# A change to a kernel

A Trainium2 kernel in raw Bass. Each change is traced through the code before it is run; then its result is given, and at the end why.

## The inputs

From the reference program:

~~~python
D_MODEL = 1024
BATCH = 1
SEQ = 256
DEPTH = 2
GRID_W = 64
CTX_LEN = 256
N_BRANCH = 4
WA = 256
CONF_K = 31
NA_HEADS = 4
NA_HEAD_DIM = 64
WB = NA_HEADS * NA_HEAD_DIM
NA_WIN_ROWS = 8
NA_WIN_COLS = 16
ATTN_SCALE = NA_HEAD_DIM ** -0.5
WC = 256
SC_K = 3
WD = 256
HY_ORDER = 2
HY_SHORT_K = 3
HY_PE_BANDS = 16
HY_PE_DIM = 1 + 2 * HY_PE_BANDS
HY_FILT_HID = 64
HY_FAST_DECAY = 0.3
HY_SLOW_DECAY = 1.5
HY_DECAY_TARGET = 1e-2
D_FF = 2816
N_MOD = 9
LN_EPS = 1e-5
ALPHA = (2 * DEPTH) ** 0.25
BETA = (8 * DEPTH) ** -0.25
OFF_A = 0
OFF_Q = OFF_A + 2 * WA
OFF_K = OFF_Q + WB
OFF_V = OFF_K + WB
OFF_SB = OFF_V + WB
OFF_SC = OFF_SB + WC
OFF_SX = OFF_SC + WC
OFF_HV = OFF_SX + WC
OFF_G = OFF_HV + (1 + HY_ORDER) * WD
P_IN = OFF_G + N_BRANCH * D_MODEL
kernel_name = 'hybrid_conv_na_hyena_diffusion_block'
~~~

The reference program's inputs, by name, type and shape:

~~~text
x: float32 [1, 256, 1024]
c: float32 [1, 1024]
ctx: float32 [1, 256, 1024]
c_ctx: float32 [1024]
w_mod: float32 [2, 1024, 9216]
b_mod: float32 [2, 9216]
post_ln_g: float32 [2, 3, 1024]
post_ln_b: float32 [2, 3, 1024]
ffn_w_in: float32 [2, 2, 1024, 5632]
ffn_w_out: float32 [2, 2, 2816, 1024]
w_in: float32 [2, 1024, 6912]
b_in: float32 [2, 6912]
conf_dw_w: float32 [2, 31, 256]
conf_dw_b: float32 [2, 256]
conf_ln_g: float32 [2, 256]
conf_ln_b: float32 [2, 256]
conf_w_proj: float32 [2, 256, 1024]
na_rpb: float32 [2, 4, 15, 31]
na_w_proj: float32 [2, 256, 1024]
sc_conv_w: float32 [2, 3, 256]
sc_w_proj: float32 [2, 256, 1024]
hy_sconv_w: float32 [2, 3, 768]
hy_sconv_b: float32 [2, 768]
hy_w1: float32 [2, 33, 64]
hy_b1: float32 [2, 64]
hy_w2: float32 [2, 64, 64]
hy_b2: float32 [2, 64]
hy_freq: float32 [2, 2, 64]
hy_w3: float32 [2, 64, 1024]
hy_bias: float32 [2, 2, 256]
hy_w_proj: float32 [2, 256, 1024]
w_out: float32 [2, 1024, 1024]
b_out: float32 [2, 1024]
~~~

## The kernel

This version passes the check below. Parts that the changes do not touch are left out, as marked.

~~~python
import math
from contextlib import ExitStack
import numpy as np
import concourse.bass as bass
from concourse import mybir
F32 = mybir.dt.float32
F32R = mybir.dt.float32r
ACT = mybir.ActivationFunctionType
ALU = mybir.AluOpType
AX = mybir.AxisListType
P = 128
D = 1024
KD = D // P
SEQ = 256
TOK = 2 * SEQ
DEPTH = 2
D_FF = 2816
JF = D_FF // P
CHUNKS = (8, 8, 6)
N_MOD = 9
MODT = N_MOD * KD
# ... lines 22 to 28 left out
GRID_W = 64
# ... lines 30 to 36 left out
LN_EPS = 1e-5
ALPHA = (2 * DEPTH) ** 0.25
# ... lines 39 to 44 left out
M_G = 22
VROW = {"b_mod": (0, 0), "b_in": (0, 72),
# ... lines 47 to 50 left out
WIN_ORDER = (0, 1, 2, 3, 16, 17, 18, 19, 20, 21, 4, 5, 6, 7, 8, 9, 10, 11, 12, 13, 14, 15)
N_WIN = len(WIN_ORDER)
# ... lines 53 to 58 left out
    at, modq, proj = {}, {}, set()
# ... lines 60 to 81 left out
AT, MODQ, PROJ, UNITS = plan()
# ... lines 83 to 95 left out
def modbase(f, kind, c):
    n = MOD_FIRST // 4
    for ff in range(N_SUB):
        for cc, j in enumerate(CHUNKS):
            if (ff, "in", cc) == (f, kind, c):
                return n
            n += (j // 2) if MOD_IN[ff][cc] else 0
            if (ff, "out", cc) == (f, kind, c):
                return n
            n += 2 if MOD_OUT[ff][cc] else 0
def win_tokens(l, m):
    return TOK if l < DEPTH - 1 or 6 <= m < 10 else SEQ
def build(nc, a, out):
    ctx = ExitStack()
    with ctx:
        def sb(name, shape, dt=F32):
            return ctx.enter_context(nc.sbuf_tensor(name, shape, dt))
        def sem(name):
            return ctx.enter_context(nc.semaphore(name))
        X = sb("X", [P, KD, TOK])
        Y = sb("Y", [P, KD, TOK])
        Hh = sb("Hh", [P, KD, TOK], F32R)
        Hl = sb("Hl", [P, KD, TOK], F32R)
# ... lines 119 to 136 left out
        bmod2 = sb("bmod2", [P, DEPTH * MODT, 2])
        modv = sb("modv", [P, DEPTH * MODT, 2])
        S4 = sb("S4", [P, KD, 4], F32R)
        modrow = sb("modrow", [4, 4, P])
        sel = sb("sel", [4, 2])
# ... lines 142 to 151 stand in the diff
        acc2 = E[:, 4608:5120]
        Yf = Y[:].rearrange("p k t -> p (k t)")
        qk = Wk[:, 0:2048].rearrange("p (i t) -> p i t", i=4)
        vtok = Wk[:, 2048:3072].rearrange("p (i c) -> p i c", i=4)
# ... lines 156 to 161 left out
        cpad = E[:, 0:1144].rearrange("p (i s t) -> p i s t", i=2, s=2)
        cacc = E[:, 1144:2168].rearrange("p (i t) -> p i t", i=2)
        scpad = E[:, 2168:3200].rearrange("p (i s t) -> p i s t", i=2, s=2)
        sbb = E[:, 3200:4224].rearrange("p (i t) -> p i t", i=2)
        tmpa = E[:, 4224:5248].rearrange("p (i t) -> p i t", i=2)
        cmean, cvar, crstd, cnmr = (E[:, 2168 + 512 * i:2680 + 512 * i] for i in range(4))
        csq = tmpa
        sbuf_s = [E[:, 512 * i:512 * i + 512] for i in range(2)]
        sbuf_p = [E[:, 1024 + 512 * i:1536 + 512 * i] for i in range(2)]
        sbuf_pT = [E[:, 2048 + 512 * i:2560 + 512 * i].rearrange("p (k q) -> p k q", k=4) for i in range(2)]
        obuf = E[:, 3072:4096].rearrange("p (i t) -> p i t", i=2)
        hprod = [E[:, 4096 + 512 * i:4608 + 512 * i] for i in range(2)]
# ... lines 174 to 193 left out
        ident, invD, invB, ones = (mats[:, i, :] for i in range(4))
        bank = [ctx.enter_context(nc.psum_tensor(f"bank{i}", [P, 512], F32)) for i in range(8)]
# ... lines 196 to 215 left out
        x_turned = sem("x_turned")
        x_tile = sem("x_tile")
        sq_tile = sem("sq_tile")
        acc_step = sem("acc_step")
# ... lines 220 to 229 stand in the diff
        mcol_mm = sem("mcol_mm")
        mod_done = sem("mod_done")
        silu_done = sem("silu_done")
        prod_done = sem("prod_done")
        u_hi = sem("u_hi")
        u_lo = sem("u_lo")
        out_evac = sem("out_evac")
        resid = sem("resid")
# ... lines 238 to 286 left out
        NB0 = len([1 for s in range(2) for h in range(HEADS) for q in range(2)])
        def lnt(n):
            return TOK if n <= 8 else SEQ
# ... lines 290 to 297 stand in the diff
        NHT = 18
        NST = 2 + 6 + 2
        NCV = 8
# ... lines 301 to 308 left out
        def _(sp):
            def unit(u, k, it, per, srcs):
                sp.wait_ge(lo_done, FREE_LO + 2 * (u - 1) + it * (2 * per))
                sp.nop(nofuse=True)
                for lo, n, src in srcs:
                    sp.dma_start(raw[u % 2][:, lo:lo + n, :], src).then_inc(w_landed[u % 2], 16)
# ... lines 315 to 320 left out
            def rows(w, c0):
                return w.rearrange("(k p) n -> p k n", p=P)[:, :, bass.ds(c0, P)]
# ... lines 323 to 336 left out
            def ffn(f):
                l, s = f // 2, f % 2
                if f in (1, 2):
                    sp.wait_ge(unit_done, AT["wout", 0])
                j0 = 0
                for c, n in enumerate(CHUNKS):
                    u0, q0 = AT["in", f, c], MODQ["in", f, c]
                    body = body_in(MOD_IN[f][c])
                    with sp.Fori(0, n // 2) as it:
                        for kind, x, i in body:
                            if kind == "m":
                                mod_unit(q0, it, 4, x)
                            else:
                                src = rows(a["ffn_w_in"][l, s],
                                           (D_FF if kind == "g" else 0) + (j0 + x) * P + it * 2 * P)
                                unit(u0 + i, KD, it, 4, [(0, KD, src)])
                    u0, q0 = AT["out", f, c], MODQ["out", f, c]
                    body = body_out(MOD_OUT[f][c])
                    with sp.Fori(0, 2) as it:
                        for kind, x, i in body:
                            if kind == "m":
                                mod_unit(q0, it, 2, x)
                            else:
                                w = a["ffn_w_out"][l, s, j0 * P:(j0 + n) * P, :]
# ... lines 361 to 366 stand in the diff
                    for h in range(HEADS):
                        off = ((l * HEADS + h) * RPB_R + WIN_ROWS - 1 - r) * RPB_C + WIN_COLS - 1 - (GRID_W - 1)
                        src = bass.AP(tensor=rpb.tensor, offset=rpb.offset + off,
# ... lines 370 to 378 stand in the diff
                        for i, b in enumerate((0, 1, None, 2, 3)):
                            if b is None:
                                srcs = [(2 * n, BT, rows(a[w][l], d * P + it * 2 * P)) for n, w in
                                        enumerate(("conf_w_proj", "na_w_proj", "sc_w_proj", "hy_w_proj"))]
                            else:
                                srcs = [(0, KD, rows(a["w_in"][l], (M_G + KD * b + d) * P + it * 2 * P))]
                            unit(u0 + 5 * d + i, KD, it, 10, srcs)
                u0 = AT["wout", l]
                with sp.Fori(0, KD // 4) as it:
                    for i in range(4):
                        unit(u0 + i, KD, it, 4, [(0, KD, rows(a["w_out"][l], i * P + it * 4 * P))])
# ... lines 390 to 398 left out
        def _(pool):
            pool.memset(Wk[:, 0:1024], 0.0).then_inc(zero_done, 1)
            pool.wait_ge(zero_done, 1)
            def vload(l, name, src):
                g, r = VROW[name]
                n, w = src.shape
                pool.dma_start(vrow[r:r + n, l, g, 0:w], src).then_inc(s_const, 16)
# ... lines 406 to 413 left out
            for l in range(DEPTH):
# ... lines 415 to 428 left out
                vload(l, "hy_b2", a["hy_b2"][l:l + 1])
                vload(l, "hy_f", a["hy_freq"][l])
                pool.dma_start(fw1[:, l, :], a["hy_w1"][l]).then_inc(s_const, 16)
# ... lines 432 to 442 stand in the diff
                        if k == 0:
                            pool.tensor_copy(acc1[:, 0:T], X[:, k, 0:T]).then_inc(acc_step, 1)
                        else:
                            pool.wait_ge(acc_step, base - 1)
                            pool.tensor_tensor(acc1[:, 0:T], acc1[:, 0:T], X[:, k, 0:T],
                                               ALU.add).then_inc(acc_step, 1)
# ... lines 449 to 458 stand in the diff
                pool.wait_ge(s_rtab, 16 * 16 * (l + 1))
                pool.wait_ge(t_sub, 8 * (6 * l + 2) + KD)
                k = 8 * l
                for q in range(2):
                    for half in range(2):
                        rows = slice(GRID_W * half, GRID_W * half + GRID_W)
                        v = rtab[rows, q, :, :, 0:GRID_W - WIN_COLS].rearrange("p h r c -> p (h r) c")
# ... lines 466 to 470 left out
                        v = rtab[rows, q, :, :, WIN_COLS:GRID_W].rearrange("p h r c -> p (h r) c")
                        pool.affine_select(out=v, in_=v, compare_op=ALU.is_ge, fill=MASKED,
                                           base=GRID_W - 1 + WIN_COLS // 2 - 1 - WIN_COLS,
                                           pattern=[[0, HEADS * ROWS], [-1, GRID_W - WIN_COLS]],
                                           channel_multiplier=-1).then_inc(r_mask, 1)
# ... lines 476 to 488 stand in the diff
            for l in range(DEPTH):
                for sub in range(3):
                    n = 6 * l + 2 * sub + 1
                    sum_sq(n, True)
                    if n < NLN - 1:
# ... lines 494 to 498 left out
        def _(act):
            def hi(u, it=0, per=0):
# ... lines 501 to 504 left out
                for h in range(2):
                    k = slice(h * KD // 2, (h + 1) * KD // 2)
                    nc.scalar.activation(wh[u % 2][:, k, :], raw[u % 2][:, k, :], ACT.Copy).then_inc(hi_done, 1)
# ... lines 508 to 510 left out
            def mhi(q, it=0, step=0):
# ... lines 512 to 514 left out
                nc.scalar.activation(mwh[q % 2], mraw[:, q % 2, :, :], ACT.Copy).then_inc(mhi_done, 1)
            def rows_out(q, n_prev, it, step, nm):
                act.wait_ge(munit_done, q + 1 + it * step)
                act.wait_ge(mcol_mm, n_prev + it)
                nc.scalar.activation(modrow[:, 0:nm, :],
                                     bank[6][0:4, 0:nm * P].rearrange("p (i c) -> p i c", i=nm),
                                     ACT.Copy).then_inc(mrow_done, 1)
# ... lines 522 to 524 left out
            for s in range(2):
                nc.scalar.activation(S4[:, :, 2 * s], cs[:, 8 * s:8 * s + 8], ACT.Copy).then_inc(s4hi, 1)
# ... lines 527 to 529 left out
            for l in range(DEPTH):
                nc.scalar.activation(vec[:, l, :, :], bank[l][:, 0:NG * P].rearrange("p (g c) -> p g c", g=NG),
                                     ACT.Copy).then_inc(cols_done, 1)
# ... lines 533 to 535 left out
            nc.scalar.activation(modrow[:, 0:4, :], bank[6][0:4, :].rearrange("p (i c) -> p i c", i=4),
                                 ACT.Copy).then_inc(mrow_done, 1)
            for k in range(KD):
                act.wait_ge(x_turned, k + 1)
                nc.scalar.activation(X[:, k, :], bank[4 + k % 2][:], ACT.Copy, scale=ALPHA).then_inc(x_tile, 1)
                act.wait_ge(x_tile, k + 1)
                if k >= 2:
                    act.wait_ge(acc_step, k - 1)
                nc.scalar.activation(sq[k % 2][:], X[:, k, :], ACT.Square).then_inc(sq_tile, 1)
            with act.Fori(0, MOD_FIRST // 4 - 1) as it:
                for i in range(4):
                    mhi(6 + i, it, 4)
                rows_out(7, 1, it, 4, 4)
# ... lines 549 to 598 stand in the diff
                if x == nm - 1:
                    rows_out(q + x, nbody, it, step, nm)
            def hidden(f, c, x, u, it):
                T = ffn_tok(f)
                J = f * JF + sum(CHUNKS[:c]) + x
                nc.scalar.activation(tt[x][:, 0:T], bank[2 * x + 1][:, 0:T], ACT.Silu).then_inc(silu_done, 1)
                act.wait_ge(prod_done, FREE + J + 1 + it * 2)
                nc.scalar.activation(Uh[:, bass.ds(it * 2 + x, 1), 0:T].rearrange("p o t -> p (o t)"),
                                     sq[x][:, 0:T], ACT.Copy).then_inc(u_hi, 1)
            def tail(n, m):
                T = lnt(n)
                act.wait_ge(resid, 8 * (n // 2) + m + 1)
                if m >= 2:
                    act.wait_ge(acc_step, n_acc + 2 * (m - 1))
                nc.scalar.activation(sq[m % 2][:, 0:T], X[:, m, 0:T], ACT.Square).then_inc(sq_tile, 1)
            def ffn(f):
                l, s = f // 2, f % 2
                n = 6 * l + (1 if s == 0 else 5)
                for c, nj in enumerate(CHUNKS):
                    u0, q0, nm = AT["in", f, c], MODQ["in", f, c], MOD_IN[f][c]
                    nb_ = modbase(f, "in", c)
# ... lines 620 to 654 left out
            def filters():
                act.wait_ge(acc_step, KD)
                for l in range(DEPTH):
# ... lines 658 to 666 left out
                    nc.scalar.activation(fn, fn, ACT.Sqrt).then_inc(f_a, 1)
            def branch_hi(l, b, src, S):
                nc.scalar.activation(Bh[:, b, :, 0:S * SEQ], src[:, :, 0:S * SEQ], ACT.Copy).then_inc(b_hi, 1)
            def mixer(l):
                S = streams(l)
                T = S * SEQ
                u0 = AT["win", l]
                for i, m in enumerate(WIN_ORDER):
# ... lines 675 to 678 left out
                    src = bank[i % 4]
# ... lines 680 to 703 left out
                    nc.scalar.activation(o, v, f, bias=b).then_inc(win_evac, 1)
# ... lines 705 to 721 left out
                for i in range(BT):
                    act.wait_ge(c_v, 8 * l + 6 + 2 * i)
                    nc.scalar.activation(cacc[:, i, 0:T], cacc[:, i, 0:T], ACT.Silu, bias=col(l, "conf_be", i),
                                         scale=col(l, "conf_g", i)).then_inc(c_silu, 1)
# ... lines 726 to 731 left out
                for n in range(nb + 3):
                    if n < nb:
# ... lines 734 to 737 left out
                        nc.scalar.activation(sbuf_p[n % 2][:, 0:K], sbuf_s[n % 2][:, 0:K], ACT.Exp,
                                             bias=nmax[:, n % 2:n % 2 + 1],
# ... lines 740 to 750 left out
                    if 0 <= m < nb:
# ... lines 752 to 754 left out
                        nc.scalar.activation(obuf[rr, h // 2, s * SEQ + q * P:s * SEQ + (q + 1) * P],
                                             bank[7 - 4 * (m % 2)][rr, 0:P], ACT.Identity,
                                             bias=col(l, "b_in", 8 + h // 2, rr)).then_inc(at_oc, 1)
# ... lines 758 to 767 left out
                with act.Fori(0, KD // 2) as it:
                    for d in range(2):
                        for i, b in enumerate((0, 1, None, 2, 3)):
# ... lines 771 to 776 left out
                            nc.scalar.activation(
                                tt[b % 2][:, 0:T], bank[4 + b][:, 0:T], ACT.Sigmoid,
                                bias=vec[:, l, 0, bass.ds(it * 2 + VROW["b_in"][1] + M_G + KD * b + d, 1)])\
# ... lines 780 to 806 left out
            for i in range(4):
                act.wait_ge(o_turn, i + 1)
                nc.scalar.activation(xrow[:, i // 2, (i % 2) * 512:(i % 2 + 1) * 512], bank[4 + i][:],
                                     ACT.Copy).then_inc(o_copy, 1)
        @block.vector
        def _(dve):
            V = nc.vector
            def lo(u, it=0, per=0):
                for h in range(2):
                    k = slice(h * KD // 2, (h + 1) * KD // 2)
                    dve.wait_ge(hi_done, 2 * u + 1 + h + it * (2 * per))
                    V.tensor_tensor(wl[u % 2][:, k, :], raw[u % 2][:, k, :], wh[u % 2][:, k, :].bitcast(F32),
                                    ALU.subtract).then_inc(lo_done, 1)
            def mlo(q, it=0, step=0):
                dve.wait_ge(mhi_done, q + 1 + it * step)
                V.tensor_tensor(mwl[q % 2], mraw[:, q % 2, :, :], mwh[q % 2].bitcast(F32),
                                ALU.subtract).then_inc(mlo_done, 1)
# ... lines 824 to 826 left out
            def mod_cols(q0, it, step, nbody, nm):
                dve.wait_ge(mcol_mm, nbody + 1 + it)
                V.tensor_tensor(modv[:, bass.ds(it * step + q0, nm), :],
                                bank[7][:, 0:2 * nm].rearrange("p (i s) -> p i s", s=2),
                                bmod2[:, bass.ds(it * step + q0, nm), :], ALU.add).then_inc(mod_done, 1)
# ... lines 832 to 838 left out
            for s in range(2):
                V.tensor_tensor(S4[:, :, 2 * s + 1], cs[:, 8 * s:8 * s + 8], S4[:, :, 2 * s].bitcast(F32),
                                ALU.subtract).then_inc(s4lo, 1)
# ... lines 842 to 845 left out
            for l in range(DEPTH):
                for s in range(2):
                    V.tensor_copy(bmod2[:, l * MODT:(l + 1) * MODT, s], vec[:, l, 0, 0:MODT]).then_inc(cols_fix, 1)
                    nfix += 1
            dve.wait_ge(cols_fix, nfix)
            for l in range(DEPTH):
                v = bmod2[:, l * MODT:(l + 1) * MODT, :].rearrange("p (i k) s -> p i (k s)", i=3)
                V.tensor_scalar(v[:, :, 16:32], v[:, :, 16:32], 1.0, None, ALU.add).then_inc(cols_fix, 1)
                for r in (0, 24):
                    w = vec[:, l, 1, r:r + (24 if l < DEPTH - 1 else 16)]
                    V.tensor_scalar(w, w, ALPHA, None, ALU.mult).then_inc(cols_fix, 1)
# ... lines 857 to 867 left out
            def filters():
                for l in range(DEPTH):
                    B = FV * l
                    def sine_arg(i):
# ... lines 872 to 875 left out
                        V.tensor_scalar(farg, bank[i][0:FH, 0:SEQ], b, fr, ALU.add, ALU.mult).then_inc(f_v, 1)
                        dve.wait_ge(f_v, c + 1)
                        V.tensor_scalar(fk, farg, 1.0 / TWO_PI, ROUND, ALU.mult, ALU.add).then_inc(f_v, 1)
                        dve.wait_ge(f_v, c + 2)
                        V.tensor_scalar(fk, fk, ROUND, -PI_HI, ALU.subtract, ALU.mult).then_inc(f_v, 1)
                        dve.wait_ge(f_v, c + 3)
                        V.tensor_tensor(farg, farg, fk, ALU.add).then_inc(f_v, 1)
                        dve.wait_ge(f_v, c + 4)
                        V.scalar_tensor_tensor(out=farg, in0=fk, scalar=PI_LO / PI_HI, in1=farg, op0=ALU.mult,
                                               op1=ALU.add).then_inc(f_v, 1)
# ... lines 886 to 890 left out
                    for t in range(2):
                        for o in range(ORDER):
                            dve.wait_ge(f_mm, FM * l + 2 + 2 * t + o + 1)
                            dve.wait_ge(f_v, c)
                            V.tensor_tensor(filt[:, o, :, :], bank[2 + o][:].rearrange("p (r c) -> p r c", r=2),
                                            decay[:, t, :, :], ALU.mult).then_inc(f_v, 1)
                            c += 1
                            dve.wait_ge(f_v, c)
                            V.tensor_tensor(hp[:, t, o, :], filt[:, o, 0, :], filt[:, o, 1, :],
                                            ALU.add).then_inc(f_v, 1)
                            V.tensor_tensor(hm[:, t, o, :], filt[:, o, 0, :], filt[:, o, 1, :],
                                            ALU.subtract).then_inc(f_v, 1)
                            c += 2
                    dve.wait_ge(f_mm, FM * l + 7)
                    V.tensor_scalar(fn, bank[4][:], 0.5, 1e-6, ALU.mult, ALU.add).then_inc(f_v, 1)
                    dve.wait_ge(f_a, 5 * (l + 1))
                    V.reciprocal(fn, fn).then_inc(f_v, 1)
                    dve.wait_ge(f_v, B + 2 * FS + 14)
                    for r in range(2):
                        for f in range(2):
                            dve.wait_ge(f_mm, FM * l + 8 + 2 * r + f)
# ... lines 912 to 950 stand in the diff
                dve.wait_ge(silu_done, J + 1 + it * 2)
                V.tensor_tensor(sq[x][:, 0:T], tt[x][:, 0:T], bank[2 * x][:, 0:T],
                                ALU.mult).then_inc(prod_done, 1)
                dve.wait_ge(u_hi, J + 1 + it * 2)
                V.tensor_tensor(Ul[:, bass.ds(it * 2 + x, 1), 0:T].rearrange("p o t -> p (o t)"),
                                sq[x][:, 0:T],
                                Uh[:, bass.ds(it * 2 + x, 1), 0:T].rearrange("p o t -> p (o t)").bitcast(F32),
                                ALU.subtract).then_inc(u_lo, 1)
            def partial(f, c, x, u, it):
                T = ffn_tok(f)
                dve.wait_ge(unit_done, u + 1 + it * 4)
                y = Y[:, bass.ds(it * 4 + x, 1), 0:T].rearrange("p o t -> p (o t)")
                if c == 0:
                    V.tensor_copy(y, bank[4 + x % 2][:, 0:T]).then_inc(out_evac, 1)
                else:
                    V.tensor_tensor(y, bank[4 + x % 2][:, 0:T], y, ALU.add).then_inc(out_evac, 1)
# ... lines 967 to 969 left out
            def tail(n, m, u, y):
                T = lnt(n)
                l = n // 6
                dve.wait_ge(unit_done, u + 1)
                if y is None:
                    V.tensor_scalar(tt[m % 2][:, 0:T], bank[4 + m % 2][:, 0:T], col(l, "b_out", m), None,
                                    ALU.add).then_inc(out_evac, 1)
                else:
                    V.tensor_tensor(tt[m % 2][:, 0:T], bank[4 + m % 2][:, 0:T], y, ALU.add).then_inc(out_evac, 1)
# ... lines 979 to 983 left out
                i.then_inc(resid, 1)
            def set_gate(n, mod_bodies):
                l, sub = n // 6, (n % 6) // 2
                q = l * MODT + 24 * sub + 16
                dve.wait_ge(mod_done, mod_bodies)
                if n > 1:
                    dve.wait_ge(resid, 8 * (n // 2))
                V.tensor_scalar(gate[:], modv[:, q:q + 8, :], 1.0 if sub == 1 else 0.5, None,
                                ALU.mult).then_inc(gate_rdy, 1)
# ... lines 993 to 1039 left out
            def mixer(l):
                S = streams(l)
# ... lines 1042 to 1045 left out
                dve.wait_ge(h_lo, 24 * l + 16)
# ... lines 1047 to 1050 left out
                def conf_tap(j):
                    nonlocal ct
                    for i in range(BT):
                        src = cpad[:, i, 0:S, j:j + SEQ]
# ... lines 1055 to 1064 left out
                def hy_short(i):
# ... lines 1066 to 1068 left out
                    for j in range(3):
                        src = hvpad[:, i, 0:S, j:j + SEQ]
# ... lines 1071 to 1106 left out
                for j in range(3):
                    for i in range(BT):
                        dst = tmpa[:, i, 0:T].rearrange("p (s t) -> p s t", s=S)
                        src = scpad[:, i, 0:S, j:j + SEQ]
# ... lines 1111 to 1213 left out
                with dve.Fori(0, KD // 2) as it:
                    for d in range(2):
                        base = mix_at(l, d)
                        for i, b in enumerate((0, 1, None, 2, 3)):
                            u = u0 + 5 * d + i
                            nxt(u, it, 10)
                            for b in {2: (0, 1), 3: (2,), 4: (3,)}.get(i, ()):
# ... lines 1221 to 1227 left out
                                V.tensor_tensor(acc2[:, 0:T], tt[b % 2][:, 0:T], bank[b][:, 0:T],
                                                ALU.mult).then_inc(mix_step, 1)
                                dve.wait_ge(mix_step, base + 2 * b + it * 14)
                                V.tensor_tensor(acc1[:, 0:T], acc1[:, 0:T], acc2[:, 0:T],
                                                ALU.add).then_inc(mix_step, 1)
                        dve.wait_ge(m_hi, 8 * l + d + 1 + it * 2)
                        V.tensor_tensor(Ul[:, bass.ds(it * 2 + d, 1), 0:T].rearrange("p o t -> p (o t)"),
                                        acc1[:, 0:T],
                                        Uh[:, bass.ds(it * 2 + d, 1), 0:T].rearrange("p o t -> p (o t)").bitcast(F32),
                                        ALU.subtract).then_inc(m_lo, 1)
# ... lines 1238 to 1261 left out
        def _(pe):
            T_ = nc.tensor
# ... lines 1264 to 1277 left out
            def mod_turn(nbody, nm, it=0):
                pe.wait_ge(mrow_done, nbody + 1 + it)
                if nbody:
                    pe.wait_ge(mod_done, nbody + it)
# ... lines 1282 to 1285 left out
            T_.transpose(bank[2][:, 0:16], crow, ident[0:16, 0:16]).then_inc(turned, 1)
# ... lines 1287 to 1296 left out
            for k in range(KD):
                if k >= 2:
                    pe.wait_ge(x_tile, k - 1)
# ... lines 1300 to 1307 left out
            def filters():
                for l in range(DEPTH):
# ... lines 1310 to 1312 left out
                    T_.matmul(bank[0][0:FH, 0:SEQ], fw1[:, l, :], zT, start=True, stop=True).then_inc(f_mm, 1)
                    pe.wait_ge(f_a, 5 * l + 1)
                    T_.matmul(bank[1][0:FH, 0:SEQ], fw2[:, l, :], fh, start=True, stop=True).then_inc(f_mm, 1)
                    pe.wait_ge(f_a, 5 * l + 2)
                    for t in range(2):
                        for o in range(ORDER):
                            if t:
                                pe.wait_ge(f_v, FV * l + 2 * FS + 3 * o + 1)
                            T_.matmul(bank[2 + o][:], fh[:, t * P:(t + 1) * P], fw3[:, l, o * 512:(o + 1) * 512],
                                      start=True, stop=True).then_inc(f_mm, 1)
                    pe.wait_ge(f_a, 5 * l + 4)
                    for i in range(4):
                        m = T_.matmul(bank[4][:], ones, hsq[:, i // 2, i % 2, :], start=(i == 0), stop=(i == 3))
                    m.then_inc(f_mm, 1)
                    for r, h in ((0, hp), (1, hm)):
                        for f in range(2):
                            for t in range(2):
                                m = T_.matmul(bank[2 * r + f][:], dft[:, r, t, f * P:(f + 1) * P],
# ... lines 1331 to 1352 stand in the diff
                n = 6 * l + (0 if s == 0 else 4)
                for c, nj in enumerate(CHUNKS):
                    J0 = f * JF + sum(CHUNKS[:c])
                    u0, q0, nm = AT["in", f, c], MODQ["in", f, c], MOD_IN[f][c]
                    body = body_in(nm)
                    nb_ = modbase(f, "in", c)
                    with pe.Fori(0, nj // 2) as it:
                        first_main = True
                        for kind, x, i in body:
# ... lines 1362 to 1365 left out
                            if kind == "a":
                                pe.wait_ge(prod_done, FREE + J0 + x - 1 + it * 2)
                            o = bank[2 * x + (kind == "g")][:, 0:T]
                            for k in range(KD):
                                split_in(u, k, it, 4)
                                if c == 0 and first_main:
                                    pe.wait_ge(h_lo, 4 * n + k + 1)
                                m = split3(o, k, u % 2, Hh[:, k, 0:T], Hl[:, k, 0:T], k == 0, k == KD - 1)
                            first_main = False
                            m.then_inc(unit_done, 1)
                        if nm:
                            mod_turn(nb_, nm, it)
# ... lines 1378 to 1384 stand in the diff
                            u = u0 + i
                            if kind == "m":
                                mod_unit(q0 + x, x, it, 2)
                                continue
# ... lines 1389 to 1394 stand in the diff
                        if nm:
                            mod_turn(nb_, nm, it)
            def n_evac_pe(f, c):
                return 56 * (f // 2) + (32 if f % 2 else 0) + 8 * c
            def mixer(l):
                S = streams(l)
                T = S * SEQ
                n = 6 * l + 2
                u0 = AT["win", l]
                nw = N_WIN * l
                for i, m in enumerate(WIN_ORDER):
# ... lines 1406 to 1409 left out
                    if 8 <= m < 10:
                        split_in(u, KD // 2)
                        for t in range(4):
                            o = bank[i % 4][:, t * P:(t + 1) * P]
                            tk = slice(t * P, (t + 1) * P)
# ... lines 1415 to 1418 left out
                    else:
                        for k in range(KD):
                            split_in(u, k)
                            if i == 0:
                                pe.wait_ge(h_lo, 4 * n + k + 1)
# ... lines 1424 to 1434 left out
                pe.wait_ge(win_evac, N_WIN * (l + 1))
# ... lines 1436 to 1450 left out
                for n_ in range(nb + 3):
                    if n_ < nb:
# ... lines 1453 to 1461 left out
                        T_.matmul(bank[4 + n_ % 2][:, 0:K], qs, ks, start=True, stop=True).then_inc(at_s, 1)
# ... lines 1463 to 1605 left out
~~~

## The check

Each version is built for the chip and then run in the instruction-level simulator with its race detector on. The run must end, and the outputs must be finite and agree with the reference within bounds. A version can fail by a data race, a semaphore race, a deadlock, NaN or inf, wrong values, a read of memory that it has not written, or a refusal by the build. The simulator fills memory that was never written with NaN and refuses most reads of bytes that still belong to an earlier tile.

## Change 1, to the kernel above

~~~diff
--- before.py
+++ after.py
@@ -142,10 +142,10 @@
         gate = sb("gate", [P, KD, 2])
         small = sb("small", [P, 64])
         E = sb("E", [P, 5248])
-        mean = E[:, 0:512]
-        var = E[:, 512:1024]
-        rstd = E[:, 1024:1536]
-        nmr = E[:, 1536:2048]
+        var = E[:, 0:P]
+        rstd = E[:, P:2 * P]
+        nmr = E[:, 2 * P:3 * P]
+        nmr_all = E[:, 1536:2048]
         tt = [E[:, 2048:2560], E[:, 2560:3072]]
         sq = [E[:, 3072:3584], E[:, 3584:4096]]
         acc1 = E[:, 4096:4608]
@@ -220,10 +220,13 @@
         stat_mm = sem("stat_mm")
         stat_cp = sem("stat_cp")
         stat_v = sem("stat_v")
+        stat_all = sem("stat_all")
+        nmr_cp = sem("nmr_cp")
         stat_sd = sem("stat_sd")
         t_mul = sem("t_mul")
         t_sub = sem("t_sub")
         h_full = sem("h_full")
+        h_fullv = sem("h_fullv")
         h_hi = sem("h_hi")
         h_lo = sem("h_lo")
         mrow_done = sem("mrow_done")
@@ -290,8 +293,13 @@
         def ffn_tok(f):
             return TOK if f < 3 else SEQ
         NLN = 6 * DEPTH
+        V_TILES = (2, 5)
         def hfull_at(n, k):
-            return sum(8 * (lnt(x) // SEQ) for x in range(0, n, 2)) + (k + 1) * (lnt(n) // SEQ)
+            return sum((KD - len(V_TILES)) * (lnt(x) // SEQ) for x in range(0, n, 2)) + \
+                sum(lnt(n) // SEQ for x in range(k + 1) if x not in V_TILES)
+        KSUM = KD - 2
+        def acc_at(i):
+            return KD + i * (2 * KD + KSUM)
         FS = 6
         FV = 2 * FS + 12 + 2 + 4
         FM = 2 + 4 + 1 + 4
@@ -361,6 +369,10 @@
                                 unit(u0 + i, n, it, 4, [(0, n, rows(w, x * P + it * 4 * P))])
                     j0 += n
             def mixer(l):
+                def win_units(first, last):
+                    for i in range(first, last):
+                        unit(AT["win", l] + i, KD, 0, 0, [(0, KD, rows(a["w_in"][l], WIN_ORDER[i] * P))])
+                win_units(0, 2)
                 sp.wait_ge(unit_done, AT["win", l])
                 rpb = a["na_rpb"]
                 for r in range(ROWS):
@@ -370,9 +382,7 @@
                                       ap=[[1, GRID_W], [RPB_C, ROWS], [1, GRID_W]])
                         sp.dma_start(rtab[GRID_W * (r % 2):GRID_W * (r % 2 + 1), r // 2, h, :, :],
                                      src).then_inc(s_rtab, 16)
-                u0 = AT["win", l]
-                for i, m in enumerate(WIN_ORDER):
-                    unit(u0 + i, KD, 0, 0, [(0, KD, rows(a["w_in"][l], m * P))])
+                win_units(2, N_WIN)
                 u0 = AT["gate", l]
                 with sp.Fori(0, KD // 2) as it:
                     for d in range(2):
@@ -432,11 +442,11 @@
                 pool.dma_start(fw2[:, l, :], a["hy_w2"][l]).then_inc(s_const, 16)
                 pool.dma_start(fw3[:, l, :], a["hy_w3"][l]).then_inc(s_const, 16)
             n_acc = 0
-            n_sub = 0
             def sum_sq(n, with_x):
                 nonlocal n_acc
                 T = lnt(n)
-                for k in range(KD):
+                for k in range(KD if with_x or n == 0 else KSUM):
+                    src = sq[k % 2] if with_x or n == 0 else Y[:, k, :]
                     base = n_acc
                     if with_x:
                         pool.wait_ge(resid, 8 * (n // 2) + k + 1)
@@ -449,10 +459,10 @@
                         n_acc += 1
                     pool.wait_ge(sq_tile, 8 * n + k + 1)
                     if k == 0:
-                        pool.tensor_copy(acc2[:, 0:T], sq[k % 2][:, 0:T]).then_inc(acc_step, 1)
+                        pool.tensor_copy(acc2[:, 0:T], src[:, 0:T]).then_inc(acc_step, 1)
                     else:
                         pool.wait_ge(acc_step, base)
-                        pool.tensor_tensor(acc2[:, 0:T], acc2[:, 0:T], sq[k % 2][:, 0:T],
+                        pool.tensor_tensor(acc2[:, 0:T], acc2[:, 0:T], src[:, 0:T],
                                            ALU.add).then_inc(acc_step, 1)
                     n_acc += 1
             def masks(l):
@@ -476,13 +486,11 @@
                         k += 2
                         pool.wait_ge(r_mask, k)
             def apply_mod(n):
-                nonlocal n_sub
                 T = lnt(n)
-                pool.wait_ge(stat_v, 4 * n + 4)
+                pool.wait_ge(nmr_cp, n // 2 + 1)
                 for k in range(KD):
-                    n_sub += 1
                     pool.wait_ge(t_mul, 8 * n + k + 1)
-                    pool.tensor_tensor(tt[k % 2][:, 0:T], tt[k % 2][:, 0:T], nmr[:, 0:T],
+                    pool.tensor_tensor(Y[:, k, 0:T], Y[:, k, 0:T], nmr_all[:, 0:T],
                                        ALU.subtract).then_inc(t_sub, 1)
             sum_sq(0, False)
             apply_mod(0)
@@ -549,50 +557,46 @@
             hi(0)
             hi(1)
             n_x = KD
-            n_h = 0
             n_acc = KD
             def stats(n):
                 T = lnt(n)
+                rows = slice(0, T // 4)
                 act.wait_ge(stat_mm, 2 * n + 1)
-                nc.scalar.activation(mean[:, 0:T], bank[0][:, 0:T], ACT.Copy).then_inc(stat_cp, 1)
-                nc.scalar.activation(var[:, 0:T], bank[0][:, 0:T], ACT.Square).then_inc(stat_cp, 1)
+                nc.scalar.activation(var[rows], bank[0][rows, 0:P], ACT.Square).then_inc(stat_cp, 1)
                 act.wait_ge(stat_v, 4 * n + 2)
-                nc.scalar.activation(var[:, 0:T], var[:, 0:T], ACT.Sqrt).then_inc(stat_sd, 1)
+                nc.scalar.activation(var[rows], var[rows], ACT.Sqrt).then_inc(stat_sd, 1)
+                if n % 2 == 0:
+                    act.wait_ge(stat_all, 2 * n + 2)
+                    nc.scalar.activation(nmr_all[:, 0:T], bank[3][:, 0:T], ACT.Copy).then_inc(nmr_cp, 1)
             def apply_post(n):
                 nonlocal n_x, n_acc
                 T, l, i = lnt(n), n // 6, (n % 6) // 2
-                last = n == NLN - 1
-                n_acc += 2 * KD
                 for k in range(KD):
                     act.wait_ge(t_sub, 8 * n + k + 1)
-                    nc.scalar.activation(X[:, k, 0:T], tt[k % 2][:, 0:T], ACT.Identity,
+                    nc.scalar.activation(X[:, k, 0:T], Y[:, k, 0:T], ACT.Identity,
                                          bias=col(l, "ln_b", 8 * i + k), scale=col(l, "ln_g", 8 * i + k))\
                         .then_inc(x_tile, 1)
                     n_x += 1
-                    if not last:
-                        T2 = lnt(n + 1)
+                    if n < NLN - 1:
                         act.wait_ge(x_tile, n_x)
-                        act.wait_ge(acc_step, n_acc if k < 2 else n_acc + k - 1)
-                        nc.scalar.activation(sq[k % 2][:, 0:T2], X[:, k, 0:T2], ACT.Square).then_inc(sq_tile, 1)
-                if not last:
-                    n_acc += KD
+                        nc.scalar.activation(Y[:, k, 0:T], X[:, k, 0:T], ACT.Square).then_inc(sq_tile, 1)
+                n_acc += 2 * KD + KSUM
             def apply_mod(n):
-                nonlocal n_h
                 T, l, i = lnt(n), n // 6, (n % 6) // 2
                 act.wait_ge(mod_done, modbase((0, 1, 1, 2, 3, 3)[n // 2], "in", 0))
                 for k in range(KD):
-                    act.wait_ge(t_sub, 8 * n + k + 1)
-                    if k >= 2:
-                        act.wait_ge(h_lo, n_h - 1)
-                    for s in range(T // SEQ):
-                        t = slice(s * SEQ, (s + 1) * SEQ)
-                        q = l * MODT + 24 * i + k
-                        nc.scalar.activation(sq[k % 2][:, t], tt[k % 2][:, t], ACT.Identity,
-                                             bias=modv[:, q, s:s + 1], scale=modv[:, q + 8, s:s + 1])\
-                            .then_inc(h_full, 1)
-                    n_h += 1
-                    act.wait_ge(h_full, hfull_at(n, k))
-                    nc.scalar.activation(Hh[:, k, 0:T], sq[k % 2][:, 0:T], ACT.Copy).then_inc(h_hi, 1)
+                    if k in V_TILES:
+                        act.wait_ge(h_fullv, len(V_TILES) * (n // 2) + V_TILES.index(k) + 1)
+                    else:
+                        act.wait_ge(t_sub, 8 * n + k + 1)
+                        for s in range(T // SEQ):
+                            t = slice(s * SEQ, (s + 1) * SEQ)
+                            q = l * MODT + 24 * i + k
+                            nc.scalar.activation(Y[:, k, t], Y[:, k, t], ACT.Identity,
+                                                 bias=modv[:, q, s:s + 1], scale=modv[:, q + 8, s:s + 1])\
+                                .then_inc(h_full, 1)
+                        act.wait_ge(h_full, hfull_at(n, k))
+                    nc.scalar.activation(Hh[:, k, 0:T], Y[:, k, 0:T], ACT.Copy).then_inc(h_hi, 1)
             def mod_step(q, it, step, x, nbody, nm, ahead):
                 if ahead:
                     mhi(q + x + 2, it, step)
@@ -912,39 +916,53 @@
                             V.tensor_tensor(spec[:, l, r, f, :, :].rearrange("p o c -> p (o c)"),
                                             bank[2 * r + f][:], fn, ALU.mult).then_inc(f_v, 1)
             def stats(n):
-                T = lnt(n)
+                rows = slice(0, lnt(n) // 4)
                 eps = LN_EPS if n % 2 else LN_EPS * ALPHA * ALPHA
                 dve.wait_ge(stat_mm, 2 * n + 2)
-                dve.wait_ge(stat_cp, 2 * n + 2)
-                V.tensor_tensor(var[:, 0:T], bank[1][:, 0:T], var[:, 0:T], ALU.subtract).then_inc(stat_v, 1)
+                dve.wait_ge(stat_cp, n + 1)
+                V.tensor_tensor(var[rows], bank[1][rows, 0:P], var[rows], ALU.subtract).then_inc(stat_v, 1)
                 dve.wait_ge(stat_v, 4 * n + 1)
-                V.tensor_scalar(var[:, 0:T], var[:, 0:T], 0.0, eps, ALU.max, ALU.add).then_inc(stat_v, 1)
+                V.tensor_scalar(var[rows], var[rows], 0.0, eps, ALU.max, ALU.add).then_inc(stat_v, 1)
                 dve.wait_ge(stat_sd, n + 1)
-                V.reciprocal(rstd[:, 0:T], var[:, 0:T]).then_inc(stat_v, 1)
+                V.reciprocal(rstd[rows], var[rows]).then_inc(stat_v, 1)
                 dve.wait_ge(stat_v, 4 * n + 3)
-                V.tensor_tensor(nmr[:, 0:T], mean[:, 0:T], rstd[:, 0:T], ALU.mult).then_inc(stat_v, 1)
+                V.tensor_tensor(nmr[rows], bank[0][rows, 0:P], rstd[rows], ALU.mult).then_inc(stat_v, 1)
+            def times_rstd(n, k):
+                T = lnt(n)
+                V.tensor_tensor(Y[:, k, 0:T], X[:, k, 0:T], bank[2][:, 0:T], ALU.mult).then_inc(t_mul, 1)
             def apply_post(n):
                 T = lnt(n)
-                dve.wait_ge(stat_v, 4 * n + 4)
+                dve.wait_ge(stat_all, 2 * n + 1)
+                times_rstd(n, 0)
+                dve.wait_ge(stat_all, 2 * n + 2)
                 for k in range(KD):
-                    if k >= 2:
-                        dve.wait_ge(x_tile, 8 * ((n + 1) // 2) + k - 1)
-                    V.tensor_tensor(tt[k % 2][:, 0:T], X[:, k, 0:T], rstd[:, 0:T], ALU.mult).then_inc(t_mul, 1)
+                    if k + 1 < KD:
+                        times_rstd(n, k + 1)
                     dve.wait_ge(t_mul, 8 * n + k + 1)
-                    V.tensor_tensor(tt[k % 2][:, 0:T], tt[k % 2][:, 0:T], nmr[:, 0:T],
+                    V.tensor_tensor(Y[:, k, 0:T], Y[:, k, 0:T], bank[3][:, 0:T],
                                     ALU.subtract).then_inc(t_sub, 1)
             def apply_mod(n):
-                T = lnt(n)
+                T, l, i = lnt(n), n // 6, (n % 6) // 2
                 def low(k):
                     dve.wait_ge(h_hi, 4 * n + k + 1)
-                    V.tensor_tensor(Hl[:, k, 0:T], sq[k % 2][:, 0:T], Hh[:, k, 0:T].bitcast(F32),
+                    V.tensor_tensor(Hl[:, k, 0:T], Y[:, k, 0:T], Hh[:, k, 0:T].bitcast(F32),
                                     ALU.subtract).then_inc(h_lo, 1)
+                dve.wait_ge(stat_all, 2 * n + 1)
+                dve.wait_ge(mod_done, modbase((0, 1, 1, 2, 3, 3)[n // 2], "in", 0))
                 for k in range(KD):
-                    if k >= 2:
-                        low(k - 2)
-                    V.tensor_tensor(tt[k % 2][:, 0:T], X[:, k, 0:T], rstd[:, 0:T], ALU.mult).then_inc(t_mul, 1)
-                low(KD - 2)
-                low(KD - 1)
+                    times_rstd(n, k)
+                    if k >= 3:
+                        low(k - 3)
+                    if k - 1 in V_TILES:
+                        dve.wait_ge(t_sub, 8 * n + k)
+                        for s in range(T // SEQ):
+                            t = slice(s * SEQ, (s + 1) * SEQ)
+                            q = l * MODT + 24 * i + k - 1
+                            h = V.tensor_scalar(Y[:, k - 1, t], Y[:, k - 1, t], modv[:, q + 8, s:s + 1],
+                                                modv[:, q, s:s + 1], ALU.mult, ALU.add)
+                        h.then_inc(h_fullv, 1)
+                for k in range(KD - 3, KD):
+                    low(k)
             def hidden(f, c, x, it):
                 T = ffn_tok(f)
                 J = f * JF + sum(CHUNKS[:c]) + x
@@ -1331,22 +1349,41 @@
                                               h[:, t, :, :].rearrange("p o c -> p (o c)"),
                                               start=(t == 0), stop=(t == 1))
                             m.then_inc(f_mm, 1)
+            def mean_of(b, x, T, first, last):
+                for j in range(T // P):
+                    m = T_.matmul(bank[b][32 * j:32 * j + 32, 0:P], invD[:, 0:32], x[:, j * P:(j + 1) * P],
+                                  start=first, stop=last)
+                return m
+            def to_all(n):
+                T = lnt(n)
+                for i, v in enumerate((rstd, nmr)):
+                    pe.wait_ge(stat_v, 4 * n + 3 + i)
+                    for j in range(T // P):
+                        m = T_.matmul(bank[2 + i][:, j * P:(j + 1) * P], ones[32 * j:32 * j + 1, :],
+                                      v[32 * j:32 * j + 1, :], start=True, stop=True)
+                    m.then_inc(stat_all, 1)
             def stats_direct(n):
                 T = lnt(n)
                 if n == 0:
                     pe.wait_ge(f_v, FV * DEPTH)
                 for k in range(KD):
                     pe.wait_ge(x_tile, 8 * (n // 2) + k + 1)
-                    m = T_.matmul(bank[0][:, 0:T], invD, X[:, k, 0:T], start=(k == 0), stop=(k == KD - 1))
+                    m = mean_of(0, X[:, k, :], T, k == 0, k == KD - 1)
                 m.then_inc(stat_mm, 1)
-                pe.wait_ge(acc_step, 24 * (n // 2) + 8)
-                T_.matmul(bank[1][:, 0:T], invD, acc2[:, 0:T], start=True, stop=True).then_inc(stat_mm, 1)
+                if n:
+                    for k in range(KSUM, KD):
+                        pe.wait_ge(sq_tile, 8 * n + k + 1)
+                        mean_of(1, Y[:, k, :], T, k == KSUM, False)
+                pe.wait_ge(acc_step, acc_at(n // 2))
+                mean_of(1, acc2, T, n == 0, True).then_inc(stat_mm, 1)
+                to_all(n)
             def stats_sums(n):
                 T = lnt(n)
-                pe.wait_ge(acc_step, 24 * (n // 2) + 8 + 15)
-                T_.matmul(bank[0][:, 0:T], invD, acc1[:, 0:T], start=True, stop=True).then_inc(stat_mm, 1)
-                pe.wait_ge(acc_step, 24 * (n // 2) + 8 + 16)
-                T_.matmul(bank[1][:, 0:T], invD, acc2[:, 0:T], start=True, stop=True).then_inc(stat_mm, 1)
+                pe.wait_ge(acc_step, acc_at(n // 2) + 2 * KD - 1)
+                mean_of(0, acc1, T, True, True).then_inc(stat_mm, 1)
+                pe.wait_ge(acc_step, acc_at(n // 2) + 2 * KD)
+                mean_of(1, acc2, T, True, True).then_inc(stat_mm, 1)
+                to_all(n)
             def ffn(f):
                 T = ffn_tok(f)
                 l, s = f // 2, f % 2
@@ -1378,7 +1415,6 @@
                     u0, q0, nm = AT["out", f, c], MODQ["out", f, c], MOD_OUT[f][c]
                     body = body_out(nm)
                     nb_ = modbase(f, "out", c)
-                    pe.wait_ge(u_lo, J0 + nj)
                     ev = n_evac_pe(f, c)
                     with pe.Fori(0, 2) as it:
                         for kind, x, i in body:
@@ -1389,6 +1425,8 @@
                             pe.wait_ge(out_evac, FREE + ev + x - 1 + it * 4)
                             for k in range(nj):
                                 split_in(u, k, it, 4)
+                                if x == 0:
+                                    pe.wait_ge(u_lo, J0 + k + 1)
                                 m = split3(bank[4 + x % 2][:, 0:T], k, u % 2, Uh[:, k, 0:T], Ul[:, k, 0:T],
                                            k == 0, k == nj - 1)
                             m.then_inc(unit_done, 1)
~~~

### Trace

**Step 1. The hunks in order.**
- Buffers: `mean` goes. `var`, `rstd` and `nmr` shrink to 128 columns at E 0, 128 and 256. `nmr_all` takes E 1536:2048.
- Semaphores `stat_all`, `nmr_cp` and `h_fullv` are added.
- `hfull_at` skips `V_TILES` (2, 5). `KSUM` = 6 and `acc_at` are new.
- SP: the first two win units are loaded before the `unit_done` wait and the rtab DMAs.
- Pool: `sum_sq` takes squares from Y for even n > 0, six tiles only. `apply_mod` works on Y with `nmr_all`.
- ACT: statistics on `rows`, a copy of bank 3, and squares and modulation in Y.
- DVE: statistics on `rows`, operands from banks 2 and 3, modulation of tiles 2 and 5, and `low` three tiles behind.
- PE: `mean_of` (32-row outputs), `to_all` (K=1 broadcast into banks 2 and 3), new sums, and `u_lo` waited per k.

**Step 2. `mean_of`.** The output is `bank[b][32 * j:32 * j + 32, 0:P]` and the weights are `invD[:, 0:32]`. T=512 gives j=0..3 and 128 rows; T=256 gives j=0,1 and 64 rows. `rows = slice(0, T // 4)` gives 128 and 64, so no unwritten row is read. Is accumulation broken by interleaving j? The PSUM page of the Trainium skill clears has_written per bank and written quadrant; each j is its own quadrant, so groups stay separate. For n=2 on bank 1, k=6 starts, k=7 adds, and `mean_of(1, acc2, T, n == 0, True)` adds with start False. For n=0 acc2 starts alone. The sum is complete.

**Step 3. `to_all`.** `ones[32 * j:32 * j + 1, :]` against `v[32 * j:32 * j + 1, :]` gives K=1, M=128, N=128 at columns jP of bank 2 or 3. Row 32j holds token block j, so every partition receives the right statistic. Each start clears the bank's bits but no data, and nothing accumulates afterwards.

Do the four row tiles collide? The tensor-engine page lets tiles of different row groups run concurrently, and the PSUM page says TensorE writes from different row tiles to one bank and quadrant need software ordering. Here j=0..3 use four row groups and write all quadrants of one bank with no wait between them. That is a real hazard on silicon. The columns are disjoint and all four sit on one queue, so an address-based race check sees no overlap. Whether the simulator models this collision is not shown. It stays open as a risk. Start partition 96 for operand and output is among those the page lists.

**Step 4. Banks 2 and 3 against other users.** Before n=0, `pe.wait_ge(f_v, FV * DEPTH)` ends the filter reads. After an FFN, the stats wait for `acc_step`, which follows `resid`, which DVE issues after its reads of the hidden banks. After `apply_mod`, DVE reads bank 2 until `t_mul` 8n+8. Pool's `t_sub`, then `h_full`, `h_hi` and `h_lo` 4n+8 follow, and PE waits every `h_lo` in its first main unit. ACT's bank 3 copy precedes `nmr_cp`, on which Pool waits. While PE writes bank 3, DVE may read bank 2 in `times_rstd(n, 0)`; the banks differ. DVE takes only one PSUM input per instruction, and Pool takes `nmr_all` from SBUF. These accesses are ordered.

**Step 5. Statistics counts.** `stat_cp` rises once per n, and DVE waits n+1. `stat_v` still rises four times: 4n+1, +2, +3, +4. PE waits 4n+3 for rstd and 4n+4 for nmr, and `stat_all` reaches 2n+1 and 2n+2. `nmr_cp` rises on even n, and n//2+1 is 1, 2, 3 for n=0, 2, 4. No count is off.

**Step 6. `acc_step`.** Pool gives 8 for n=0, 16 for n=1 and 6 for n=2: 30. `acc_at(1)` = 8 + 22 = 30. For n=1, acc1's last add is 8+15=23 and acc2's is 24, matching the two waits. ACT's `n_acc` goes 8, 30, 52, so `tail` for n=3, m=2 waits 32, which is the first acc2 copy from `sq[0]`. `sq_tile` rises eight times per n, so PE's waits 8n+7 and 8n+8 fit.

**Step 7. Y as scratch.** `apply_post`: `times_rstd` writes Y[k], DVE subtracts after `t_mul`, ACT reads after `t_sub`, and Square overwrites Y[k] after `x_tile`. Pool reads squares 0..5 and PE 6 and 7. Does `apply_mod(n+1)` overwrite them too soon? DVE waits `stat_all` 2n+3, which follows `stat_mm`, which follows PE's reads and Pool's sums. Square uses T of n rather than n+1: 7 and 8 are both 512, 9 and 10 both 256. The following FFN's Y partials come after all of `h_lo`. The lines that may place other buffers over `Yf` are left out, rtab's location among them; no conflict can be claimed from print.

**Step 8. `apply_mod` loops.** Trips k=0,1,2 multiply. At k=3: `low(0)` waits `h_hi` 4n+1, which needs only `t_sub` 8n+1; then tile 2 waits `t_sub` 8n+3, which needs `t_mul` already issued. At k=5 `low(2)` waits on ACT, which waits on `h_fullv` 1, raised at k=3. At k=6 `low(3)`, then tile 5 on `t_sub` 8n+6. The end runs `low(5..7)`. There is no cycle.

`h_full` is 12 for n=0 (T=512), with `hfull_at(0, 3)` = 6: tiles 0, 1, 3 twice each. Good. For tiles 2 and 5 only the second half increments `h_fullv`. Does the first half land before ACT reads? The PSUM page gives the VectorE queue strict FIFO, and the first write is issued earlier on it; the vector page's stale-read warning concerns back-to-back reads within DVE. This rests on in-order completion, a minor risk. The scalars `modv` are covered by the new `mod_done` wait. It names the same count ACT waited on, whose bodies must precede this phase for ACT to proceed; DVE's own order of those bodies is partly left out.

**Step 9. SP and `u_lo`.** Units AT+0 and AT+1 still wait `lo_done` for their raw slot, so moving them up overwrites nothing. In FFN out, the first main unit at it=0, if x=0 leads as the body names suggest, waits J0+k+1 for each k up to nj; later units are covered. Each `u_lo` follows its `u_hi`, so Uh and Ul are both ready.

**Step 10. Weighing.** Counts, lifetimes and operand rules hold in the printed lines. The riskiest new access is the set of four row-tile writes into one bank in `to_all`, closed for address overlap by the disjoint columns `j * P:(j + 1) * P` but not for a modelled bank conflict. Next is a hidden alias of Y. The forecast is a pass, with a data race as the likeliest alternative.

Verdict before the run: it passes the check (chance of passing: 62 in 100).

### Result

The version failed with a data race.

~~~text
PsumBankConflict: PSUM bank conflict (core 0): PE WRITE(bank2) and the earlier PE WRITE(bank2) both use PSUM bank 2, partitions 0-31, and nothing orders them: the earlier instruction is PE instruction #384 and engine PE is only synchronized with PE instructions through #383. PSUM collision: two Tensor Engine matmuls from different row tiles (stationary operands at SBUF partitions 0 and 32, tiling mode 32x128) write the same PSUM bank quadrant (partitions 0-127 and 0-127) without ordering. The PE array runs different row tiles of one tiling mode concurrently; on trn2 this is NRT error 1004 (PSUM_COLLISION) at 4 or more fp32 columns per matmul and silently wrong sums at 1-2 columns.
Prior Instruction I-10944 :  PE Matmult wait:S[stat_v]>=3 out=[dt.float32@bank2_set:[[512, 128], [1, 128]]] in=[dt.float32@E_set+128:[[5248, 1], [1, 128]], dt.float32@mats_set+384:[[512, 1], [1, 128]]] start_tensor_calc=True stop_tensor_calc=True tile_size=(32, 128) tile_position=(0, 0) 
Current Instruction I-10945 :  PE Matmult out=[dt.float32@bank2_set+128:[[512, 128], [1, 128]]] in=[dt.float32@E_set+168064:[[5248, 1], [1, 128]], dt.float32@mats_set+16768:[[512, 1], [1, 128]]] start_tensor_calc=True stop_tensor_calc=True tile_size=(32, 128) tile_position=(32, 0) 
~~~

## Trying a fix

Step 3 found it: PE #384, the `to_all` matmul at tile_position (0, 0), and its successor at (32, 0) both write bank2 unordered. A repair must make each row tile's write wait for its predecessor's completion; the same loop writes bank 3, so both are covered.

~~~diff
--- before.py
+++ after.py
@@ -222,4 +222,5 @@
         stat_v = sem("stat_v")
         stat_all = sem("stat_all")
+        row_mm = sem("row_mm")
         nmr_cp = sem("nmr_cp")
         stat_sd = sem("stat_sd")
@@ -1355,9 +1356,15 @@
                                   start=first, stop=last)
                 return m
+            n_row = 0
             def to_all(n):
+                nonlocal n_row
                 T = lnt(n)
                 for i, v in enumerate((rstd, nmr)):
                     pe.wait_ge(stat_v, 4 * n + 3 + i)
                     for j in range(T // P):
+                        if j:
+                            m.then_inc(row_mm, 1)
+                            n_row += 1
+                            pe.wait_ge(row_mm, n_row)
                         m = T_.matmul(bank[2 + i][:, j * P:(j + 1) * P], ones[32 * j:32 * j + 1, :],
                                       v[32 * j:32 * j + 1, :], start=True, stop=True)
~~~

Every matmul before the last in a bank raises `row_mm`, and the next waits for that exact count; only the last raises `stat_all`, so its totals stay 2n+1 and 2n+2. Across n, the `stat_v` waits already follow the readers of the previous broadcast. The column tiles of `mean_of` share one row tile. The new risks are one more semaphore and a fault later in the run that this early stop hid, such as an alias of `Y`. A pass is likelier. Chance of passing: 76 in 100.

The patched version passed the check.

The run confirms that ordering the writes inside each bank clears the conflict; it did not test bank 3 alone, and the patched version was not run on a chip. The patch cures the fault and keeps all of change 1, but gives up overlap among the row tiles of a bank. "A repair must make each row tile's write wait" is too narrow: sending the row tiles to different banks would also satisfy the rule.

## Why change 1 failed

The deciding rule is in the Trainium skill's PSUM page: the hazard between row tiles of one tiling mode goes by bank and quadrant, so software must order two such writes where they share both, and disjoint columns do not help.

A chip would be harmed: the page gives error 1004 at four or more fp32 columns, and each matmul here writes 128 (not run).

Before change 1, the printed statistics matmuls passed all of `invD`, so their stationary operands were not row slices.

The trace in hindsight. Step 3 reached the four writes and cited the right rule, then set against it that "an address-based race check sees no overlap" and left it open as a risk. That the checker goes by addresses was assumed. The check's list of failures names "a data race" and does not limit it to overlapping addresses.

Step 10 ranked the access as the riskiest, but again set the disjoint columns against the hazard and forecast a pass, although no printed line ordered the four writes.

Step 2 holds: `mean_of` varies the output partitions, which makes column tiles on disjoint quadrants, and the PSUM page permits those.

Step 8's open point, that only the last half increments `h_fullv`, rests on DVE completing in order; a strict FIFO queue as cited there does not by itself state that. The patched version leaves those lines alone and passed. Step 7's possible alias of Y was never shown to be a fault.

To carry over. When a change slices matmul operands at partitions 0, 32, 64 and 96, check whether the resulting row tiles write one PSUM bank and quadrant without a wait between them; disjoint columns do not make that safe.
